# A change to a kernel

A Trainium2 kernel in Tile for eight cores. Each change is traced through the code before it is run; then its result is given, and at the end why.

## The inputs

From the reference program:

~~~python
D_MODEL = 1024
BATCH = 1
SEQ = 1024
DEPTH = 1
ATT_HEADS = 8
ATT_HEAD_DIM = 64
ATT_WIDTH = ATT_HEADS * ATT_HEAD_DIM
Q_BLOCK = 128
CONV_WIDTH = 512
CONV_TAPS = 31
SC_WIDTH = 512
SC_TAPS = 3
N_BRANCH = 3
_IN_SIZES = (ATT_WIDTH, ATT_WIDTH, ATT_WIDTH, ATT_HEADS,
             CONV_WIDTH, CONV_WIDTH, SC_WIDTH, SC_WIDTH, SC_WIDTH)
IN_COLS = sum(_IN_SIZES)
IN_SPLITS = [sum(_IN_SIZES[:i + 1]) for i in range(len(_IN_SIZES) - 1)]
N_EXPERTS = 32
N_GROUPS = 8
EXPERTS_PER_GROUP = N_EXPERTS // N_GROUPS
TOP_K = 2
EXPERT_FF = 512
DISPATCH_BLOCK = 256
DEEPNORM_ALPHA = (2 * DEPTH) ** 0.25
DEEPNORM_BETA = (8 * DEPTH) ** -0.25
LN_EPS = 1e-5
kernel_name = "fox_conformer_shortconv_grouped_moe_deepnorm"
_drawn_inputs = setup_float32
def setup_float32(seed: int = 0) -> dict:
    key = jax.random.key(0)
    ks = jax.random.split(key, 24)
    f32 = jnp.float32
    L, D = DEPTH, D_MODEL
    nrm = lambda k, shape: jax.random.normal(k, shape, f32)
    x = nrm(ks[0], (BATCH, SEQ, D))
    w_in = nrm(ks[1], (L, D, IN_COLS)) * D ** -0.5
    b_forget = 3.0 + 0.1 * nrm(ks[2], (L, ATT_HEADS))
    conv_w = nrm(ks[3], (L, CONV_TAPS, CONV_WIDTH)) * CONV_TAPS ** -0.5
    conv_b = 0.02 * nrm(ks[4], (L, CONV_WIDTH))
    conv_ln_g = 1.0 + 0.02 * nrm(ks[5], (L, CONV_WIDTH))
    conv_ln_b = 0.02 * nrm(ks[6], (L, CONV_WIDTH))
    sc_w = nrm(ks[7], (L, SC_TAPS, SC_WIDTH)) * SC_TAPS ** -0.5
    w_branch = nrm(ks[8], (L, N_BRANCH, ATT_WIDTH, D)) * (ATT_WIDTH ** -0.5 * DEEPNORM_BETA)
    w_gate = nrm(ks[9], (L, N_BRANCH, D, D)) * D ** -0.5
    b_gate = 0.02 * nrm(ks[10], (L, N_BRANCH, D))
    w_out = nrm(ks[11], (L, D, D)) * (D ** -0.5 * DEEPNORM_BETA)
    ln1_g = 1.0 + 0.02 * nrm(ks[12], (L, D))
    ln1_b = 0.02 * nrm(ks[13], (L, D))
    w_up = nrm(ks[14], (L, N_EXPERTS, D, 2 * EXPERT_FF)) * D ** -0.5
    w_down = nrm(ks[15], (L, N_EXPERTS, EXPERT_FF, D)) * (EXPERT_FF ** -0.5 * DEEPNORM_BETA)
    ln2_g = 1.0 + 0.02 * nrm(ks[16], (L, D))
    ln2_b = 0.02 * nrm(ks[17], (L, D))
    w_router = nrm(ks[18], (D, N_EXPERTS)) * D ** -0.5
    b_router = 0.01 * nrm(ks[19], (N_EXPERTS,))
    return {"x": x, "w_in": w_in, "b_forget": b_forget, "conv_w": conv_w,
            "conv_b": conv_b, "conv_ln_g": conv_ln_g, "conv_ln_b": conv_ln_b,
            "sc_w": sc_w, "w_branch": w_branch, "w_gate": w_gate, "b_gate": b_gate,
            "w_out": w_out, "ln1_g": ln1_g, "ln1_b": ln1_b, "w_up": w_up,
            "w_down": w_down, "ln2_g": ln2_g, "ln2_b": ln2_b,
            "w_router": w_router, "b_router": b_router}
def setup_float32(seed=0):
    import zlib
    import numpy as np
    out = dict(_drawn_inputs(seed))
    spreads = {}
    factors = {'b_forget': 34.808,
     'conv_b': 3.859,
     'conv_ln_g': 4.329,
     'conv_ln_b': 7.729,
     'b_gate': 5.446,
     'ln2_g': 8.203,
     'ln2_b': 8.23}
    for name, (base, spread) in spreads.items():
        noise = np.random.default_rng([zlib.crc32(name.encode()), seed]).standard_normal(out[name].shape)
        drawn = base * np.exp(spread * noise) if base else spread * noise
        out[name] = __import__('jax').numpy.asarray(drawn.astype(out[name].dtype))
    for name, factor in factors.items():
        out[name] = (out[name] * factor).astype(out[name].dtype)
    return out
def setup_inputs():
    return {k: jnp.asarray(v).astype(jnp.bfloat16) for k, v in setup_float32(0).items()}
~~~

## The kernel

This version passes the check below. Parts that the changes do not touch are left out, as marked.

~~~python
import concourse.bass as bass
import concourse.tile as tile
from concourse import mybir
BF = mybir.dt.bfloat16
F16 = mybir.dt.float16
F32 = mybir.dt.float32
AF = mybir.ActivationFunctionType
ALU = mybir.AluOpType
AX = mybir.AxisListType
A8 = ("core_a", "core_b", "hbm")
G = [list(range(8))]
ALPHA = 2.0 ** 0.25
# ... lines 13 to 18 stand in the diff
        "w_down": (None, A8, None, None),
        "w_gate": (None, None, None, A8),
        "b_gate": (None, None, A8),
        "conv_w": (None, None, A8),
        "conv_b": (None, A8),
        "sc_w": (None, None, A8),
        "b_forget": (None, A8),
    }
def kernel(tc, ins, outs):
    nc = tc.nc
    V, S, PE, GP, SY = nc.vector, nc.scalar, nc.tensor, nc.gpsimd, nc.sync
    pid = nc.sync.partition_id()
    with tc.sbuf_pool(name="big", bufs=1) as big, tc.sbuf_pool(name="sb", bufs=1) as sb, tc.psum_pool(name="pw", bufs=2) as pw, tc.psum_pool(name="pn", bufs=4) as pn, tc.sbuf_pool(name="tmp", bufs=2) as tp:
        def wide():
            return pw.tile([128, 1024], F32, name="wide", tag="wide")
# ... lines 34 to 98 stand in the diff
        GP.affine_select(ident[:], ones[:], pattern=[[-1, 128]], compare_op=ALU.is_equal, fill=0.0, base=0, channel_multiplier=1)
        nident = sb.tile([128, 128], BF, name="nident")
# ... lines 101 to 106 stand in the diff
        GP.affine_select(tris[:], ones[:], pattern=[[1, 128]], compare_op=ALU.is_gt, fill=0.0, base=0, channel_multiplier=-1)
        zero = sb.tile([128, 128], BF, name="zero")
        GP.memset(zero[:], 0.0)
        mS = sb.tile([128, 128], BF, name="mS")
        GP.affine_select(mS[:], zero[:], pattern=[[-1, 128]], compare_op=ALU.is_ge, fill=NEG, base=0, channel_multiplier=1)
        mT = sb.tile([128, 128], BF, name="mT")
        GP.affine_select(mT[:], zero[:], pattern=[[1, 128]], compare_op=ALU.is_ge, fill=NEG, base=0, channel_multiplier=-1)
        o512 = sb.tile([128, 128], BF, name="o512")
        GP.memset(o512[:], 1.0 / 512.0)
        rvc = sb.tile([31, 33], BF, name="rvc")
        GP.affine_select(rvc[:], ones[0:31, 0:33], pattern=[[1, 33]], compare_op=ALU.is_equal, fill=0.0, base=-31, channel_multiplier=1)
        rvs = sb.tile([3, 5], BF, name="rvs")
        GP.affine_select(rvs[:], ones[0:3, 0:5], pattern=[[1, 5]], compare_op=ALU.is_equal, fill=0.0, base=-3, channel_multiplier=1)
        io = sb.tile([128, 384], F32, name="io")
        GP.iota(io[:], pattern=[[1, 384]], base=0, channel_multiplier=0, allow_small_or_imprecise_dtypes=True)
        iob = sb.tile([128, 128], BF, name="iob")
        GP.iota(iob[:], pattern=[[1, 128]], base=0, channel_multiplier=0, allow_small_or_imprecise_dtypes=True)
        g8 = sb.tile([128, 8], F32, name="g8")
        GP.iota(g8[:], pattern=[[1, 8]], base=0, channel_multiplier=0, allow_small_or_imprecise_dtypes=True)
        r8 = sb.tile([128, 8], F32, name="r8")
# ... lines 127 to 170 stand in the diff
            V.tensor_copy(kT[0:64, h * 512:(h + 1) * 512], p[64:128, :])
        for h in range(2):
            p = narrow()
            pv = p[:, 0:260].rearrange("p (t c) -> p t c", t=4)
            for t in range(4):
                for k in range(8):
                    PE.matmul(pv[:, t], lhsT=xT[:, k, (4 * h + t) * 128:(4 * h + t + 1) * 128], rhs=wz[:, k, 448:513], start=(k == 0), stop=(k == 7))
            S.copy(vaug[:, 4 * h:4 * h + 4, 0:64], pv[:, :, 0:64])
            V.tensor_scalar(fz[:, 4 * h:4 * h + 4], pv[:, :, 64], bfb[:, 0:1], None, ALU.add)
        fa = sb.tile([128, 8], F32, name="fa")
        V.scalar_tensor_tensor(out=fa[:], in0=fz[:], scalar=-1.0, in1=fz[:], op0=ALU.mult, op1=ALU.max)
        fe = sb.tile([128, 8], F32, name="fe")
        S.activation(fe[:], fa[:], AF.Exp, scale=-1.0)
        fl = sb.tile([128, 8], F32, name="fl")
        S.activation(fl[:], fe[:], AF.Ln, bias=1.0)
        ls = sb.tile([128, 8], F32, name="ls")
        V.scalar_tensor_tensor(out=ls[:], in0=fz[:], scalar=0.0, in1=fl[:], op0=ALU.min, op1=ALU.subtract)
        cp = narrow()
        PE.matmul(cp[:, 0:8], lhsT=trif[:], rhs=ls[:], start=True, stop=False)
        for t in range(7):
            PE.matmul(cp[:, t + 1:8], lhsT=onesf[:], rhs=ls[:, t:t + 1].to_broadcast([128, 7 - t]), start=False, stop=(t == 6))
        nc3 = sb.tile([128, 8, 3], BF, name="nc3")
        cr = sb.tile([128, 8], F32, name="cr")
        cr2 = sb.tile([128, 8], F32, name="cr2")
        V.tensor_scalar(nc3[:, :, 0], cp[:, 0:8], -1.0, None, ALU.mult)
        V.scalar_tensor_tensor(out=cr[:], in0=cp[:, 0:8], scalar=-1.0, in1=nc3[:, :, 0], op0=ALU.mult, op1=ALU.subtract)
        V.tensor_copy(nc3[:, :, 1], cr[:])
        V.tensor_tensor(cr2[:], cr[:], nc3[:, :, 1], op=ALU.subtract)
        V.tensor_copy(nc3[:, :, 2], cr2[:])
        crow = wide()
# ... lines 201 to 210 stand in the diff
        for h in range(2):
            p = narrow()
            proj(128, 128, h, p[:])
            th = tp.tile([64, 512], F32, name="th", tag="t2k", bufs=3)
# ... lines 215 to 236 stand in the diff
            scc = tp.tile([64, 512], F32, name="scc", tag="t2k", bufs=3)
            S.copy(scc[:], p[64:128, :])
            for q in range(2):
                V.tensor_tensor(t2[q * 64:(q + 1) * 64, 1 + 256 * h:257 + 256 * h], p[0:64, q::2], scc[:, q::2], op=ALU.mult)
            p2 = narrow()
            proj(384, 64, h, p2[0:64, :])
            S.copy(scb[:, h * 512:(h + 1) * 512], p2[0:64, :])
# ... lines 244 to 256 stand in the diff
                sp = wide()
                n = (qt + 1) * 128
                for c0 in range(0, n, 512):
                    c1 = min(n, c0 + 512)
                    last = c1 == n
                    PE.matmul(sp[:, c0:c1], lhsT=qT[0:67, qt * 128:(qt + 1) * 128], rhs=kT[0:67, c0:c1], start=True, stop=not last)
                    if last:
                        PE.matmul(sp[:, n - 128:n], lhsT=ident[:], rhs=mS[:], start=False, stop=True)
                V.tensor_reduce(out=mcol[:, qt:qt + 1], in_=sp[:, 0:n], axis=AX.X, op=ALU.max)
                PE.matmul(mrow[96:97, (qt % 4) * 128:(qt % 4 + 1) * 128], lhsT=mcol[:, qt:qt + 1], rhs=nident[:], start=True, stop=True)
            V.tensor_copy(qT[96:97, h * 512:(h + 1) * 512], mrow[96:97, :])
            op = narrow()
            nk = 4 * h + 4
            for kt in range(nk):
                lo = max(0, kt * 128 - h * 512)
                sp = narrow()
                diag = kt >= 4 * h
                PE.matmul(sp[:, lo:512], lhsT=kT[0:97, kt * 128:(kt + 1) * 128], rhs=qT[0:97, h * 512 + lo:(h + 1) * 512], start=True, stop=not diag)
                if diag:
                    PE.matmul(sp[:, lo:lo + 128], lhsT=ident[:], rhs=mT[:], start=False, stop=True)
                pt = tp.tile([128, 512], F16, name="pt", bufs=3)
                S.activation(pt[:, lo:512], sp[:, lo:512], AF.Exp)
                PE.matmul(op[:, lo:512], lhsT=vaug[:, kt], rhs=pt[:, lo:512], start=(kt == 0), stop=(kt == nk - 1))
            rl = tp.tile([64, 512], F32, name="rl", tag="t2k", bufs=3)
# ... lines 281 to 286 stand in the diff
        for n in range(3):
            for h in range(2):
                p = narrow()
                for k in range(8):
# ... lines 291 to 299 stand in the diff
        V.tensor_scalar(clf[:], clb[:], 0.5, None, ALU.mult)
# ... lines 301 to 398 stand in the diff
        V.tensor_tensor(ge[:], ej, ei, op=ALU.is_ge)
        V.tensor_tensor(ge[:], ge[:], gt[:], op=ALU.subtract)
        V.tensor_tensor(ge[:], ge[:], L44[:].unsqueeze(1).to_broadcast([128, 8, 4, 4]), op=ALU.mult)
        V.tensor_tensor(ge[:], ge[:], gt[:], op=ALU.add)
        rk = small([128, 8, 4], "rk")
        V.tensor_reduce(out=rk[:], in_=ge[:], axis=AX.X, op=ALU.add)
        es = small([128, 8, 4], "es")
        V.scalar_tensor_tensor(out=es[:], in0=rk[:], scalar=1.5, in1=e[:], op0=ALU.is_lt, op1=ALU.mult)
        sg = small([128, 8], "sg")
        V.tensor_reduce(out=sg[:], in_=es[:], axis=AX.X, op=ALU.add)
        sm = small([128, 1], "sm")
        V.tensor_reduce(out=sm[:], in_=sg[:], axis=AX.X, op=ALU.max)
        oi = small([128, 8], "oi")
        V.scalar_tensor_tensor(out=oi[:], in0=sg[:], scalar=sm[:, 0:1], in1=r8[:], op0=ALU.is_equal, op1=ALU.mult)
        om = small([128, 1], "om")
        V.tensor_reduce(out=om[:], in_=oi[:], axis=AX.X, op=ALU.max)
        oh = small([128, 8], "oh")
        V.tensor_scalar(oh[:], oi[:], om[:, 0:1], None, ALU.is_equal)
        ohb = small([128, 8], "ohb", BF)
# ... lines 418 to 423 left out
        V.tensor_reduce(out=pos[:], in_=tmp8[:], axis=AX.X, op=ALU.add)
# ... lines 425 to 428 left out
        f2 = small([128, 1], "f2")
        V.tensor_scalar(f2[:], pos[:], 31.5, None, ALU.is_gt)
        V.tensor_tensor(f1[:], f1[:], f2[:], op=ALU.add)
        sid = small([128, 1], "sid")
        V.scalar_tensor_tensor(out=sid[:], in0=f1[:], scalar=112.0, in1=pos[:], op0=ALU.mult, op1=ALU.add)
        V.tensor_tensor(sid[:], sid[:], gid16[:], op=ALU.add)
        rsm = small([128, 1], "rsm")
        V.reciprocal(rsm[:], sm[:])
        wsel = small([128, 8, 4], "wsel")
        V.tensor_tensor(wsel[:], es[:], oh[:].unsqueeze(2).to_broadcast([128, 8, 4]), op=ALU.mult)
        w4 = small([128, 4], "w4")
        V.tensor_reduce(out=w4[:], in_=wsel[:].rearrange("p g j -> p j g"), axis=AX.X, op=ALU.add)
        V.tensor_scalar(w4[:], w4[:], rsm[:, 0:1], None, ALU.mult)
        x1w = small([128, 8], "x1w", BF)
        V.tensor_copy(x1w[:, 0:4], w4[:])
        V.tensor_tensor(x1w[:, 4:8], w4[:], x1w[:, 0:4], op=ALU.subtract)
        P = sb.tile([128, NF * 128], BF, name="P")
        V.tensor_scalar(P[:], io[:], sid[:, 0:1], None, ALU.is_equal)
        PT = sb.tile([128, NF, 128], BF, name="PT")
        ptp = narrow(BF, 1024)
# ... lines 449 to 472 stand in the diff
        epv = ep[:, 0:NF * 4].rearrange("p (f j) -> p f j", f=NF)
        PE.matmul(epv, lhsT=tris[:], rhs=mk[:], start=True, stop=False)
        for f in range(NF - 1):
            PE.matmul(epv[:, f + 1:NF, :], lhsT=ones[:], rhs=mk[:, f:f + 1, :].to_broadcast([128, NF - 1 - f, 4]), start=False, stop=(f == NF - 2))
        epos = small([128, NF, 4], "epos")
        V.scalar_tensor_tensor(out=epos[:], in0=epv, scalar=1.0, in1=mk[:], op0=ALU.add, op1=ALU.mult)
        V.tensor_scalar(epos[:], epos[:], -1.0, None, ALU.add)
        Sel = big.tile([128, NF, 4, C], BF, name="Sel", offset=143872)
        SelW = big.tile([128, NF, 4, C], BF, name="SelW", offset=146944)
        for f in range(NF):
            for j in range(4):
                V.tensor_scalar(Sel[:, f, j], iob[:], epos[:, f, j:j + 1], None, ALU.is_equal)
        for f in range(NF):
            for j in range(4):
                GP.tensor_scalar(SelW[:, f, j], Sel[:, f, j], wv[:, f, j:j + 1], None, ALU.mult)
        xg = big.tile([128, 8, 4 * C], BF, name="xg", offset=106752)
        for k in range(8):
            p = narrow()
            for f in range(NF):
                PE.matmul(p[:], lhsT=xr[:, f, k * 128:(k + 1) * 128], rhs=Sel[:, f].rearrange("p j c -> p (j c)"), start=(f == 0), stop=(f == NF - 1))
# ... lines 493 to 497 left out
        for f in range(NF):
            pt = narrow(BF, 1024)
# ... lines 500 to 503 left out
        for j in range(4):
# ... lines 505 to 509 left out
            for ft in range(4):
                for k in range(8):
                    PE.matmul(pav[:, ft], lhsT=wu[j][:, k, ft * 128:(ft + 1) * 128], rhs=xg[:, k, j * C:(j + 1) * C], start=(k == 0), stop=(k == 7))
            sl = tp.tile([128, 512], F32, name="sl", tag="t2k", bufs=3)
            S.activation(sl[:], pg[:], AF.Silu)
            hT = tp.tile([128, 4, C], BF, name="hT")
            V.tensor_tensor(hT[:].rearrange("p a c -> p (a c)"), sl[:], pa[:], op=ALU.mult)
            p = wide()
            for h in range(2):
                for ft in range(4):
                    PE.matmul(p[:, h * 512:(h + 1) * 512], lhsT=hT[:, ft], rhs=wd[j][:, ft, h * 512:(h + 1) * 512], start=(ft == 0), stop=(ft == 3))
            S.copy(yj[j][:, 0:512], p[:, 0:512])
            V.tensor_copy(yj[j][:, 512:1024], p[:, 512:1024])
        ys = big.tile([128, NF, 1024], BF, name="ys", offset=137728)
        for f in range(NF):
            p = wide()
            for h in range(2):
                for j in range(4):
                    PE.matmul(p[:, h * 512:(h + 1) * 512], lhsT=MT[:, j, f], rhs=yj[j][:, h * 512:(h + 1) * 512], start=(j == 0), stop=(j == 3))
# ... lines 529 to 543 stand in the diff
            cc.wait_inc(cc.sems[0], inc, acquire=[oa[:]])
        for t in range(8):
            (SY if t % 2 == 0 else S).dma_start(out=outs[0][0, t * 128:(t + 1) * 128, :], in_=oa[:, t])
~~~

## The check

Each version is built for the chip and then run in the instruction-level simulator with its race detector on. The run must end, and the outputs must be finite and agree with the reference within bounds. A version can fail by a data race, a semaphore race, a deadlock, NaN or inf, wrong values, a read of memory that it has not written, or a refusal by the build. The simulator fills memory that was never written with NaN and refuses most reads of bytes that still belong to an earlier tile. Tile gives a tile its slot at its first write; tiles of one tag take their slots in the order in which the code first writes them, while other ready work may be reordered; a deadlock over slots is found when the kernel is built.

## Change 1, to the kernel above

~~~diff
--- before.py
+++ after.py
@@ -13,6 +13,7 @@
 EPS = 1e-5
 NF = 3
 NEG = -1e30
+SYNC = mybir.DependencyInfo(mybir.DependencyClass.Sync, mybir.DependencyReason.DATA)
 def input_shard_spec():
     return {
         "w_up": (None, A8, None, None),
@@ -34,65 +35,81 @@
         def narrow(dt=F32, n=512):
             return pn.tile([128, n], dt, name="nar", tag="nar")
         wz = big.tile([128, 8, 513], BF, name="wz", offset=65536)
-        xn = big.tile([128, 8, 1024], BF, name="xn", offset=49152)
+        xn = [big.tile([128, 4, 1024], BF, name=f"xn{i}", offset=49152 + 8192 * i) for i in range(2)]
         def ldw(c0, off, n=64):
             return SY.dma_start(out=wz[:, :, c0:c0 + n], in_=ins["w_in"][0, :, bass.ds(off + pid * n, n)].rearrange("(p k) c -> p k c", k=8))
         x = ins["x"]
+        def ldx(t):
+            S.dma_start(out=xn[t // 4][:, t % 4], in_=x[0, t * 128:(t + 1) * 128, :])
+        cw = sb.tile([31, 64], BF, name="cw")
+        sw = sb.tile([3, 64], BF, name="sw")
+        cbb = sb.tile([128, 1], BF, name="cbb")
+        bfb = sb.tile([128, 1], BF, name="bfb")
+        bgb = sb.tile([128, 3], BF, name="bgb")
+        wg = big.tile([128, 3, 8, 128], BF, name="wg", offset=131328)
         for t in range(4):
-            S.dma_start(out=xn[:, t], in_=x[0, t * 128:(t + 1) * 128, :])
+            ldx(t)
         ldw(0, 0)
         ldw(64, 512)
+        for t in range(4, 8):
+            ldx(t)
         ldw(448, 1024)
         ldw(512, 1536, 1)
-        for t in range(4, 8):
-            S.dma_start(out=xn[:, t], in_=x[0, t * 128:(t + 1) * 128, :])
         ldw(128, 1544)
         ldw(192, 2056)
+        S.dma_start(out=bfb[:], in_=ins["b_forget"][0:1, 0:1].to_broadcast([128, 1]))
+        S.dma_start(out=cw[:], in_=ins["conv_w"][0])
+        S.dma_start(out=sw[:], in_=ins["sc_w"][0])
+        S.dma_start(out=cbb[0:64], in_=ins["conv_b"][0, :].rearrange("(p o) -> p o", o=1))
+        S.dma_start(out=cbb[64:128], in_=ins["conv_b"][0, :].rearrange("(p o) -> p o", o=1))
+        S.dma_start(out=bgb[:], in_=ins["b_gate"][0].rearrange("n p -> p n"))
         ldw(256, 3080)
         ldw(320, 3592)
         ldw(384, 2568)
-        cw = sb.tile([31, 64], BF, name="cw")
-        S.dma_start(out=cw[:], in_=ins["conv_w"][0])
-        sw = sb.tile([3, 64], BF, name="sw")
-        S.dma_start(out=sw[:], in_=ins["sc_w"][0])
-        cbb = sb.tile([128, 1], BF, name="cbb")
-        S.dma_start(out=cbb[0:64], in_=ins["conv_b"][0, :].rearrange("(p o) -> p o", o=1))
-        S.dma_start(out=cbb[64:128], in_=ins["conv_b"][0, :].rearrange("(p o) -> p o", o=1))
-        bfb = sb.tile([128, 1], BF, name="bfb")
-        S.dma_start(out=bfb[:], in_=ins["b_forget"][0:1, 0:1].to_broadcast([128, 1]))
-        bgb = sb.tile([128, 3], BF, name="bgb")
-        S.dma_start(out=bgb[:], in_=ins["b_gate"][0].rearrange("n p -> p n"))
+        for n in range(3):
+            SY.dma_start(out=wg[:, n], in_=ins["w_gate"][0, n].rearrange("(p k) c -> p k c", k=8))
         cgb = sb.tile([128, 4], BF, name="cgb")
-        S.dma_start(out=cgb[:], in_=ins["conv_ln_g"][0, :].rearrange("(k p) -> p k", p=128))
+        SY.dma_start(out=cgb[:], in_=ins["conv_ln_g"][0, :].rearrange("(k p) -> p k", p=128))
         clb = sb.tile([128, 4], BF, name="clb")
-        S.dma_start(out=clb[:], in_=ins["conv_ln_b"][0, :].rearrange("(k p) -> p k", p=128))
-        wg = big.tile([128, 3, 8, 128], BF, name="wg", offset=131328)
-        for n in range(3):
-            S.dma_start(out=wg[:, n], in_=ins["w_gate"][0, n].rearrange("(p k) c -> p k c", k=8))
+        SY.dma_start(out=clb[:], in_=ins["conv_ln_b"][0, :].rearrange("(k p) -> p k", p=128))
+        chain = []
+        def paced(out, in_, after=None):
+            d = SY.dma_start(out=out, in_=in_)
+            if after is not None:
+                tc.add_manual_dep(d.ins, after.ins.name, SYNC, reason="pace")
+            if len(chain) >= 3:
+                tc.add_manual_dep(d.ins, chain[-3].ins.name, SYNC, reason="pace")
+            chain.append(d)
+            return d
         wb = big.tile([128, 3, 4, 1024], BF, name="wb", offset=106752)
         for n in (1, 2, 0):
-            SY.dma_start(out=wb[:, n], in_=ins["w_branch"][0, n].rearrange("(k p) c -> p k c", p=128))
+            for i in range(2):
+                paced(wb[:, n, 2 * i:2 * i + 2], ins["w_branch"][0, n, 256 * i:256 * i + 256].rearrange("(k p) c -> p k c", p=128))
         wo = big.tile([128, 8, 1024], BF, name="wo", offset=90368)
-        for i in range(2):
-            SY.dma_start(out=wo[:, 4 * i:4 * i + 4], in_=ins["w_out"][0, 512 * i:512 * i + 512].rearrange("(k p) c -> p k c", p=128))
+        for i in range(4):
+            paced(wo[:, 2 * i:2 * i + 2], ins["w_out"][0, 256 * i:256 * i + 256].rearrange("(k p) c -> p k c", p=128))
         xo = sb.tile([128, 1024], BF, name="xo")
-        SY.dma_start(out=xo[:], in_=x[0, bass.ds(pid * 128, 128), :])
+        paced(xo[:], x[0, bass.ds(pid * 128, 128), :])
         lnv = {}
-        for nm in ("ln1_g", "ln1_b", "ln2_g", "ln2_b"):
+        for nm in ("ln1_g", "ln1_b"):
             t_ = sb.tile([128, 1024], BF, name=nm, tag="ln" + nm[-1])
             SY.dma_start(out=t_[:], in_=ins[nm][0:1, :].to_broadcast([128, 1024]))
             lnv[nm] = t_
+        gcb = sb.tile([128, 2, 8], BF, name="gcb")
+        for i, nm in enumerate(("ln1_g", "ln1_b")):
+            SY.dma_start(out=gcb[:, i], in_=ins[nm][0, :].rearrange("(k p) -> p k", p=128))
         wr = sb.tile([128, 8, 32], BF, name="wr")
         SY.dma_start(out=wr[:], in_=ins["w_router"][:, :].rearrange("(k p) e -> p k e", p=128))
         br_ = sb.tile([1, 32], BF, name="br_")
         SY.dma_start(out=br_[:], in_=ins["b_router"][:].rearrange("(o e) -> o e", o=1))
         wu, wd = {}, {}
-        def load_moe(j):
+        def load_moe(j, after=None):
             wu[j] = big.tile([128, 8, 1024], BF, name=f"wu{j}", offset=(0, 24576, 49152, 73984)[j])
             wd[j] = big.tile([128, 4, 1024], BF, name=f"wd{j}", offset=(16384, 40960, 65536, 90368)[j])
-            for hf in range(2):
-                SY.dma_start(out=wu[j][:, 4 * hf:4 * hf + 4], in_=ins["w_up"][0, j, 512 * hf:512 * hf + 512].rearrange("(k p) f -> p k f", p=128))
-            SY.dma_start(out=wd[j][:], in_=ins["w_down"][0, j].rearrange("(k p) f -> p k f", p=128))
+            for q in range(4):
+                paced(wu[j][:, 2 * q:2 * q + 2], ins["w_up"][0, j, 256 * q:256 * q + 256].rearrange("(k p) f -> p k f", p=128), after)
+            for q in range(2):
+                paced(wd[j][:, 2 * q:2 * q + 2], ins["w_down"][0, j, 256 * q:256 * q + 256].rearrange("(k p) f -> p k f", p=128), after)
         ones = sb.tile([128, 128], BF, name="ones")
         GP.memset(ones[:], 1.0)
         ident = sb.tile([128, 128], BF, name="ident")
@@ -101,6 +118,8 @@
         V.tensor_scalar(nident[:], ident[:], -1.0, None, ALU.mult)
         onesf = sb.tile([128, 128], F32, name="onesf")
         GP.memset(onesf[:], 1.0)
+        identf = sb.tile([128, 128], F32, name="identf")
+        GP.affine_select(identf[:], onesf[:], pattern=[[-1, 128]], compare_op=ALU.is_equal, fill=0.0, base=0, channel_multiplier=1)
         trif = sb.tile([128, 128], F32, name="trif")
         GP.affine_select(trif[:], onesf[:], pattern=[[1, 128]], compare_op=ALU.is_ge, fill=0.0, base=0, channel_multiplier=-1)
         tris = sb.tile([128, 128], BF, name="tris")
@@ -127,44 +146,42 @@
         GP.iota(r8[:], pattern=[[-1, 8]], base=8, channel_multiplier=0, allow_small_or_imprecise_dtypes=True)
         L44 = sb.tile([128, 4, 4], F32, name="L44")
         GP.affine_select(L44[:], onesf[:, 0:16].rearrange("p (a b) -> p a b", a=4), pattern=[[1, 4], [-1, 4]], compare_op=ALU.is_gt, fill=0.0, base=0, channel_multiplier=0)
-        mhalf = sb.tile([128, 128], F32, name="mhalf")
+        mhalf = sb.tile([128, 1], F32, name="mhalf")
         GP.memset(mhalf[:], -0.5)
         xT = big.tile([128, 8, 1024], BF, name="xT", offset=73984)
-        for t in range(8):
-            pt = narrow(BF, 1024)
-            ptv = pt[:].rearrange("p (k f) -> p k f", k=8)
-            for k in range(8):
-                PE.transpose(ptv[:, k], xn[:, t, k::8], ident[:])
-            if t % 2 == 0:
-                V.tensor_copy(xT[:, :, t * 128:(t + 1) * 128], ptv)
-            else:
-                S.copy(xT[:, :, t * 128:(t + 1) * 128], ptv)
-        def conv_mats(w, rv, n, name):
-            p = narrow()
-            PE.matmul(p[0:64, 0:n], lhsT=w[:], rhs=rv[:, 1:n + 1], start=True, stop=True)
-            PE.matmul(p[64:128, 0:n], lhsT=w[:], rhs=rv[:, 0:n], start=True, stop=True)
-            sc_ = sb.tile([128, n], BF, name=name + "s")
-            V.tensor_copy(sc_[:], p[:, 0:n])
-            L = sb.tile([128, n // 2, 2, 64], BF, name=name)
-            GP.tensor_tensor(L[:].rearrange("p m q c -> p (m q) c"), id2[:].unsqueeze(1).to_broadcast([128, n, 64]), sc_[:].unsqueeze(2).to_broadcast([128, n, 64]), op=ALU.mult)
-            return L
-        id2 = sb.tile([128, 64], BF, name="id2")
-        GP.tensor_tensor(id2[:], ident[:, 0:64], ident[:, 64:128], op=ALU.add)
-        Lc = conv_mats(cw, rvc, 32, "Lc")
-        Ls = conv_mats(sw, rvs, 4, "Ls")
+        def xtrans(h):
+            for t in range(4 * h, 4 * h + 4):
+                pt = narrow(BF, 1024)
+                ptv = pt[:].rearrange("p (k f) -> p k f", k=8)
+                for k in range(8):
+                    PE.transpose(ptv[:, k], xn[h][:, t % 4, k::8], ident[:])
+                if t % 2 == 0:
+                    V.tensor_copy(xT[:, :, t * 128:(t + 1) * 128], ptv)
+                else:
+                    S.copy(xT[:, :, t * 128:(t + 1) * 128], ptv)
+        xtrans(0)
         def proj(c0, m, h, out):
             for k in range(8):
                 PE.matmul(out, lhsT=wz[:, k, c0:c0 + m], rhs=xT[:, k, h * 512:(h + 1) * 512], start=(k == 0), stop=(k == 7))
-        qT = big.tile([128, 1024], BF, name="qT", offset=24576)
-        kT = big.tile([128, 1024], BF, name="kT", offset=26624)
+        def exchange(dst, src, pattern):
+            with tc.collective(replica_groups=G, shared_outs=[dst], sems=1) as cc:
+                inc = cc.remote_dma_broadcast_einops(dst, src, remote_sem=cc.sems[0], rearrange=pattern)
+                return cc.wait_inc(cc.sems[0], inc, acquire=[dst])
+        A2A = "R p S f -> S p R f"
+        def s8(t_):
+            return t_[:].rearrange("p (s f) -> p s f", s=8)
+        qT = big.tile([128, 1024], BF, name="qT", offset=49152)
+        kT = big.tile([128, 1024], BF, name="kT", offset=51200)
         GP.memset(qT[64:128, :], 0.0)
         GP.memset(kT[64:128, :], 0.0)
         GP.memset(qT[64:67, :], 1.0)
         GP.memset(kT[96:97, :], 1.0)
-        vaug = big.tile([128, 8, 128], BF, name="vaug", offset=28672)
+        vaug = big.tile([128, 8, 128], BF, name="vaug", offset=53248)
         GP.memset(vaug[:, :, 64:128], 1.0)
         fz = sb.tile([128, 8], F32, name="fz")
         for h in range(2):
+            if h == 1:
+                xtrans(1)
             p = narrow()
             proj(0, 128, h, p[:])
             S.activation(qT[0:64, h * 512:(h + 1) * 512], p[0:64, :], AF.Copy, scale=0.125)
@@ -201,10 +218,22 @@
         for t in range(8):
             PE.matmul(crow[64:67, t * 128:(t + 1) * 128], lhsT=nc3[:, t, :], rhs=ident[:], start=True, stop=True)
         V.tensor_copy(kT[64:67, :], crow[64:67, :])
-        load_moe(0)
-        u2 = big.tile([128, 527], BF, name="u2", offset=30720)
+        def conv_mats(w, rv, n, name):
+            p = narrow()
+            PE.matmul(p[0:64, 0:n], lhsT=w[:], rhs=rv[:, 1:n + 1], start=True, stop=True)
+            PE.matmul(p[64:128, 0:n], lhsT=w[:], rhs=rv[:, 0:n], start=True, stop=True)
+            sc_ = sb.tile([128, n], BF, name=name + "s")
+            V.tensor_copy(sc_[:], p[:, 0:n])
+            L = sb.tile([128, n // 2, 2, 64], BF, name=name, tag="LX" if n == 32 else "LS")
+            GP.tensor_tensor(L[:].rearrange("p m q c -> p (m q) c"), id2[:].unsqueeze(1).to_broadcast([128, n, 64]), sc_[:].unsqueeze(2).to_broadcast([128, n, 64]), op=ALU.mult)
+            return L
+        id2 = sb.tile([128, 64], BF, name="id2")
+        GP.tensor_tensor(id2[:], ident[:, 0:64], ident[:, 64:128], op=ALU.add)
+        Lc = conv_mats(cw, rvc, 32, "Lc")
+        Ls = conv_mats(sw, rvs, 4, "Ls")
+        u2 = big.tile([128, 527], BF, name="u2", offset=24576)
         GP.memset(u2[:, 0:15], 0.0)
-        t2 = big.tile([128, 513], BF, name="t2", offset=32000)
+        t2 = big.tile([128, 513], BF, name="t2", offset=26624)
         GP.memset(t2[:, 0:1], 0.0)
         cbf = sb.tile([128, 1], F32, name="cbf")
         V.tensor_copy(cbf[:], cbb[:])
@@ -215,22 +244,15 @@
             S.activation(th[:], p[64:128, :], AF.Tanh, scale=0.5)
             for q in range(2):
                 V.scalar_tensor_tensor(out=u2[q * 64:(q + 1) * 64, 15 + 256 * h:15 + 256 * h + 256], in0=th[:, q::2], scalar=1.0, in1=p[0:64, q::2], op0=ALU.add, op1=ALU.mult)
-        usend = big.tile([64, 1024], BF, name="usend", offset=37888)
+        usend = big.tile([64, 1024], BF, name="usend", offset=32768)
         cps = narrow()
         for m in range(16):
             PE.matmul(cps[:], lhsT=Lc[:, m].rearrange("p q c -> p (q c)"), rhs=u2[:, 15 - m:527 - m], start=(m == 0), stop=(m == 15))
         for q in range(2):
             S.activation(usend[:, q::2], cps[q * 64:(q + 1) * 64, :], AF.Identity, bias=cbf[q * 64:(q + 1) * 64, :], scale=0.5)
-        def exchange(dst, src, pattern):
-            with tc.collective(replica_groups=G, shared_outs=[dst], sems=1) as cc:
-                inc = cc.remote_dma_broadcast_einops(dst, src, remote_sem=cc.sems[0], rearrange=pattern)
-                cc.wait_inc(cc.sems[0], inc, acquire=[dst])
-        A2A = "R p S f -> S p R f"
-        def s8(t_):
-            return t_[:].rearrange("p (s f) -> p s f", s=8)
         urecv = big.tile([64, 8, 128], BF, name="urecv", offset=57344)
         exchange(urecv[:], s8(usend), A2A)
-        scb = big.tile([64, 1024], F32, name="scb", offset=33792)
+        scb = big.tile([64, 1024], F32, name="scb", offset=28672)
         for h in range(2):
             p = narrow()
             proj(256, 128, h, p[:])
@@ -244,13 +266,13 @@
         sps = narrow()
         for m in range(2):
             PE.matmul(sps[:], lhsT=Ls[:, m].rearrange("p q c -> p (q c)"), rhs=t2[:, 1 - m:513 - m], start=(m == 0), stop=(m == 1))
-        ssend = big.tile([64, 1024], BF, name="ssend", offset=39936)
+        ssend = big.tile([64, 1024], BF, name="ssend", offset=34816)
         for q in range(2):
             V.tensor_tensor(ssend[:, q::2], sps[q * 64:(q + 1) * 64, :], scb[:, q::2], op=ALU.mult)
         srecv = big.tile([64, 8, 128], BF, name="srecv", offset=59392)
         exchange(srecv[:], s8(ssend), A2A)
         mcol = sb.tile([128, 8], BF, name="mcol")
-        asend = big.tile([64, 1024], BF, name="asend", offset=41984)
+        asend = big.tile([64, 1024], BF, name="asend", offset=55296)
         for h in range(2):
             mrow = narrow()
             for qt in range(4 * h, 4 * h + 4):
@@ -281,6 +303,7 @@
             V.reciprocal(rl[:], op[64:128, :])
             V.tensor_tensor(asend[:, h * 512:(h + 1) * 512], op[0:64, :], rl[:], op=ALU.mult)
         arecv = big.tile([64, 8, 128], BF, name="arecv", offset=61440)
+        exchange(arecv[:], s8(asend), A2A)
         bgf = sb.tile([128, 3], F32, name="bgf")
         V.tensor_scalar(bgf[:], bgb[:], 0.5, None, ALU.mult)
         gsend = big.tile([128, 8, 3, 128], F16, name="gsend", offset=137728)
@@ -291,9 +314,27 @@
                     PE.matmul(p[:], lhsT=wg[:, n, k], rhs=xT[:, k, h * 512:(h + 1) * 512], start=(k == 0), stop=(k == 7))
                 S.activation(gsend[:, 4 * h:4 * h + 4, n, :], p[:].rearrange("p (s f) -> p s f", s=4), AF.Tanh, bias=bgf[:, n:n + 1], scale=0.5)
         grecv = big.tile([128, 8, 3, 128], F16, name="grecv", offset=143872)
-        exchange(grecv[:].rearrange("p s n f -> p s (n f)"), gsend[:].rearrange("p s n f -> p s (n f)"), A2A)
-        exchange(arecv[:], s8(asend), A2A)
+        gw = exchange(grecv[:].rearrange("p s n f -> p s (n f)"), gsend[:].rearrange("p s n f -> p s (n f)"), A2A)
+        load_moe(0)
         load_moe(1)
+        gcf = sb.tile([128, 2, 8], F32, name="gcf")
+        GP.tensor_copy(gcf[:], gcb[:])
+        wrg = sb.tile([128, 8, 32], F32, name="wrg")
+        wrb = sb.tile([128, 8, 32], F32, name="wrb")
+        GP.tensor_tensor(wrg[:], wr[:], gcf[:, 0].unsqueeze(2).to_broadcast([128, 8, 32]), op=ALU.mult)
+        GP.tensor_tensor(wrb[:], wr[:], gcf[:, 1].unsqueeze(2).to_broadcast([128, 8, 32]), op=ALU.mult)
+        brf = sb.tile([1, 32], F32, name="brf")
+        GP.tensor_copy(brf[:], br_[:])
+        cpp = narrow()
+        for k in range(8):
+            PE.matmul(cpp[:, 0:32], lhsT=onesf[:], rhs=wrg[:, k], start=(k == 0), stop=(k == 7))
+        for k in range(8):
+            PE.matmul(cpp[:, 32:64], lhsT=onesf[:], rhs=wrb[:, k], start=(k == 0), stop=False)
+        PE.matmul(cpp[:, 32:64], lhsT=onesf[0:1, :], rhs=brf[:], start=False, stop=True)
+        cgB = sb.tile([128, 32], F32, name="cgB")
+        cbB = sb.tile([128, 32], F32, name="cbB")
+        V.tensor_copy(cgB[:], cpp[:, 0:32])
+        V.tensor_copy(cbB[:], cpp[:, 32:64])
         cgf = sb.tile([128, 4], F32, name="cgf")
         V.tensor_scalar(cgf[:], cgb[:], 0.5, None, ALU.mult)
         clf = sb.tile([128, 4], F32, name="clf")
@@ -301,98 +342,119 @@
         mp = narrow()
         for r in range(8):
             PE.matmul(mp[:, 0:128], lhsT=o512[0:64, :], rhs=urecv[:, r], start=(r == 0), stop=(r == 7))
-        xc = big.tile([128, 4, 128], F32, name="xc", offset=49152)
+        xc = big.tile([128, 4, 128], F32, name="xc", offset=65536)
         for q in range(2):
             V.tensor_tensor(xc[q * 64:(q + 1) * 64], urecv[:, q::2, :], mp[0:64, 0:128].unsqueeze(1).to_broadcast([64, 4, 128]), op=ALU.subtract)
         sq = sb.tile([128, 4, 128], BF, name="sq")
         S.activation(sq[:], xc[:], AF.Square)
         vp = narrow()
         for i in range(4):
-            PE.matmul(vp[:, 0:128], lhsT=o512[:], rhs=sq[:, i], start=(i == 0), stop=(i == 3))
-        ve = sb.tile([128, 128], F32, name="ve")
-        V.tensor_scalar(ve[:], vp[:, 0:128], EPS, None, ALU.add)
-        rs = sb.tile([128, 128], F32, name="rs")
+            PE.matmul(vp[:, 0:1], lhsT=sq[:, i], rhs=o512[:, 0:1], start=(i == 0), stop=(i == 3))
+        ve = sb.tile([128, 1], F32, name="ve")
+        V.tensor_scalar(ve[:], vp[:, 0:1], EPS, None, ALU.add)
+        rs = sb.tile([128, 1], F32, name="rs")
         GP.tensor_tensor(rs[:], ve[:], mhalf[:], op=ALU.pow)
-        xh = big.tile([128, 4, 128], F32, name="xh", offset=51200)
-        V.tensor_tensor(xh[:], xc[:], rs[:].unsqueeze(1).to_broadcast([128, 4, 128]), op=ALU.mult)
-        zc = big.tile([128, 4, 128], F32, name="zc", offset=53248)
+        dg = sb.tile([128, 128], F32, name="dg")
+        V.tensor_scalar(dg[:], identf[:], rs[:, 0:1], None, ALU.mult)
+        rp = narrow()
+        PE.matmul(rp[:, 0:128], lhsT=onesf[:], rhs=dg[:], start=True, stop=True)
+        xh = big.tile([128, 4, 128], F32, name="xh", offset=67584)
+        V.tensor_tensor(xh[:], xc[:], rp[:, 0:128].unsqueeze(1).to_broadcast([128, 4, 128]), op=ALU.mult)
+        zc = big.tile([128, 4, 128], F32, name="zc", offset=69632)
         for i in range(4):
             V.tensor_scalar(zc[:, i], xh[:, i], cgf[:, i:i + 1], clf[:, i:i + 1], ALU.mult, ALU.add)
-        tz = big.tile([128, 4, 128], F32, name="tz", offset=55296)
+        tz = big.tile([128, 4, 128], F32, name="tz", offset=71680)
         S.activation(tz[:], zc[:], AF.Tanh)
         brk = [sb.tile([128, 4, 128], BF, name=f"brk{n}") for n in range(3)]
         V.scalar_tensor_tensor(out=brk[1][:], in0=tz[:], scalar=1.0, in1=zc[:], op0=ALU.add, op1=ALU.mult)
         for n, r in ((2, srecv), (0, arecv)):
             for q in range(2):
                 V.tensor_copy(brk[n][q * 64:(q + 1) * 64], r[:, q::2, :])
+        mgb = sb.tile([128, 8, 128], BF, name="mgb", tag="ml")
         mg = sb.tile([128, 8, 128], F32, name="mg", tag="M4")
-        mgb = sb.tile([128, 8, 128], BF, name="mgb", tag="ml")
-        for i, n in enumerate((1, 2, 0)):
-            p = wide()
-            pv = p[:].rearrange("p (c f) -> p c f", c=8)
-            for ct in range(8):
-                for k in range(4):
-                    PE.matmul(pv[:, ct], lhsT=wb[:, n, k, ct * 128:(ct + 1) * 128], rhs=brk[n][:, k], start=(k == 0), stop=(k == 3))
-            if i == 0:
-                V.scalar_tensor_tensor(out=mg[:], in0=grecv[:, :, n, :], scalar=1.0, in1=pv, op0=ALU.add, op1=ALU.mult)
-            else:
-                tm = tp.tile([128, 8, 128], F32, name="tm", bufs=1)
-                V.scalar_tensor_tensor(out=tm[:], in0=grecv[:, :, n, :], scalar=1.0, in1=pv, op0=ALU.add, op1=ALU.mult)
-                if i == 1:
-                    GP.tensor_tensor(mg[:], mg[:], tm[:], op=ALU.add)
+        wp = wide()
+        w2 = wide()
+        parts = {1: [wp[:, 0:512], wp[:, 512:1024]], 2: [w2[:, 0:512], w2[:, 512:1024]], 0: [narrow()[:] for _ in range(2)]}
+        parts = {n: [q.rearrange("p (c f) -> p c f", c=4) for q in v] for n, v in parts.items()}
+        for n in (1, 2, 0):
+            for c in range(2):
+                for ct in range(4):
+                    c0 = (4 * c + ct) * 128
+                    for k in range(4):
+                        PE.matmul(parts[n][c][:, ct], lhsT=wb[:, n, k, c0:c0 + 128], rhs=brk[n][:, k], start=(k == 0), stop=(k == 3))
+        for n in (1, 2):
+            for c in range(2):
+                sl_ = slice(4 * c, 4 * c + 4)
+                if n == 1:
+                    V.scalar_tensor_tensor(out=mg[:, sl_], in0=grecv[:, sl_, n, :], scalar=1.0, in1=parts[n][c], op0=ALU.add, op1=ALU.mult)
                 else:
-                    V.tensor_tensor(mgb[:], mg[:], tm[:], op=ALU.add)
-        hp = wide()
-        for h in range(2):
-            for k in range(8):
-                PE.matmul(hp[:, h * 512:(h + 1) * 512], lhsT=mgb[:, k], rhs=wo[:, k, h * 512:(h + 1) * 512], start=(k == 0), stop=(k == 7))
-        load_moe(2)
-        load_moe(3)
-        def layer_norm(y, g, b, out, tag, eps):
-            st = sb.tile([128, 2, 6], F32, name="st" + tag)
+                    tm = tp.tile([128, 4, 128], F32, name="tm")
+                    V.scalar_tensor_tensor(out=tm[:], in0=grecv[:, sl_, n, :], scalar=1.0, in1=parts[n][c], op0=ALU.add, op1=ALU.mult)
+                    GP.tensor_tensor(mg[:, sl_], mg[:, sl_], tm[:], op=ALU.add)
+        for c in range(2):
+            sl_ = slice(4 * c, 4 * c + 4)
+            tm = tp.tile([128, 4, 128], F32, name="tm")
+            V.scalar_tensor_tensor(out=tm[:], in0=grecv[:, sl_, 0, :], scalar=1.0, in1=parts[0][c], op0=ALU.add, op1=ALU.mult)
+            V.tensor_tensor(mgb[:, sl_], mg[:, sl_], tm[:], op=ALU.add)
+        hp = [narrow() for _ in range(2)]
+        for c in range(2):
             for h in range(2):
-                V.bn_stats(st[:, h], y[:, h * 512:(h + 1) * 512])
+                for k in range(4 * c, 4 * c + 4):
+                    PE.matmul(hp[h][:], lhsT=mgb[:, k], rhs=wo[:, k, h * 512:(h + 1) * 512], start=(k == 0), stop=(k == 7))
+        load_moe(2, gw)
+        def small(shape, name, dt=F32):
+            return sb.tile(shape, dt, name=name)
+        def stats(st, tag, eps):
             mv = sb.tile([128, 2], F32, name="mv" + tag)
             V.bn_aggr(mv[:], st[:].rearrange("p a b -> p (a b)"))
             ve_ = sb.tile([128, 1], F32, name="ve" + tag)
             V.tensor_scalar(ve_[:], mv[:, 1:2], eps, None, ALU.add)
             rs_ = sb.tile([128, 1], F32, name="rs" + tag)
-            GP.tensor_tensor(rs_[:], ve_[:], mhalf[:, 0:1], op=ALU.pow)
-            V.tensor_scalar(y, y, mv[:, 0:1], rs_[:, 0:1], ALU.subtract, ALU.mult)
-            V.tensor_tensor(y, y, g[:], op=ALU.mult)
-            V.tensor_tensor(out, y, b[:], op=ALU.add)
+            GP.tensor_tensor(rs_[:], ve_[:], mhalf[:], op=ALU.pow)
+            return mv, rs_
         y1 = sb.tile([128, 1024], F32, name="y1", tag="Y4")
-        V.scalar_tensor_tensor(out=y1[:], in0=xo[:], scalar=2.0 * ALPHA, in1=hp[:], op0=ALU.mult, op1=ALU.add)
-        x1 = sb.tile([128, 1024], F32, name="x1")
-        layer_norm(y1[:], lnv["ln1_g"], lnv["ln1_b"], x1[:], "a", 4.0 * EPS)
+        y1T = sb.tile([128, 8, 128], F32, name="y1T", tag="M4")
+        sta = sb.tile([128, 2, 6], F32, name="sta")
+        lp = narrow()
+        raw = lp[:, 0:32]
+        for h in range(2):
+            hs = slice(h * 512, (h + 1) * 512)
+            V.scalar_tensor_tensor(out=y1[:, hs], in0=xo[:, hs], scalar=2.0 * ALPHA, in1=hp[h][:], op0=ALU.mult, op1=ALU.add)
+            V.bn_stats(sta[:, h], y1[:, hs])
+            pt = narrow()
+            for k in range(4):
+                PE.transpose(pt[:, k * 128:(k + 1) * 128], y1[:, (4 * h + k) * 128:(4 * h + k + 1) * 128], identf[:])
+            S.copy(y1T[:, 4 * h:4 * h + 4], pt[:].rearrange("p (k f) -> p k f", k=4))
+            for k in range(4 * h, 4 * h + 4):
+                PE.matmul(raw, lhsT=y1T[:, k], rhs=wrg[:, k], start=(k == 0), stop=(k == 7))
+        mv1, rs1 = stats(sta, "a", 4.0 * EPS)
+        t32 = small([128, 32], "t32")
+        lgt = small([128, 32], "lgt")
+        nmu = small([128, 1], "nmu")
+        V.tensor_scalar(nmu[:], mv1[:, 0:1], -1.0, None, ALU.mult)
+        V.scalar_tensor_tensor(out=t32[:], in0=cgB[:], scalar=nmu[:, 0:1], in1=raw, op0=ALU.mult, op1=ALU.add)
+        V.scalar_tensor_tensor(out=lgt[:], in0=t32[:], scalar=rs1[:, 0:1], in1=cbB[:], op0=ALU.mult, op1=ALU.add)
+        lg = lgt[:]
+        x1 = sb.tile([128, 1024], F32, name="x1", tag="LX")
         x1h = sb.tile([128, 1024], BF, name="x1h")
-        S.copy(x1h[:], x1[:])
-        x1l = sb.tile([128, 1024], BF, name="x1l", tag="ml")
-        V.tensor_tensor(x1l[:], x1[:], x1h[:], op=ALU.subtract)
-        x1T = sb.tile([128, 2, 8, 128], BF, name="x1T", tag="M4")
-        for i, src in enumerate((x1h, x1l)):
-            pt = narrow(BF, 1024)
-            ptv = pt[:].rearrange("p (k f) -> p k f", k=8)
-            for k in range(8):
-                PE.transpose(ptv[:, k], src[:, k * 128:(k + 1) * 128], ident[:])
-            if i == 0:
-                S.copy(x1T[:, i], ptv)
-            else:
-                V.tensor_copy(x1T[:, i], ptv)
-        lp = narrow()
-        lg = lp[:, 0:32]
-        for i in range(2):
-            for k in range(8):
-                PE.matmul(lg, lhsT=x1T[:, i, k], rhs=wr[:, k], start=(i == 0 and k == 0), stop=False)
-        PE.matmul(lg, lhsT=ones[0:1, :], rhs=br_[:], start=False, stop=True)
-        def small(shape, name, dt=F32):
-            return sb.tile(shape, dt, name=name)
+        def x1_half(h):
+            hs = slice(h * 512, (h + 1) * 512)
+            u_ = tp.tile([128, 512], F32, name="u_", tag="t2k", bufs=3)
+            S.activation(u_[:], y1[:, hs], AF.Identity, bias=nmr[:, 0:1], scale=rs1[:, 0:1])
+            GP.tensor_tensor(u_[:], u_[:], lnv["ln1_g"][:, hs], op=ALU.mult)
+            GP.tensor_tensor(x1[:, hs], u_[:], lnv["ln1_b"][:, hs], op=ALU.add)
+            S.copy(x1h[:, hs], x1[:, hs])
+        nmr = small([128, 1], "nmr")
+        V.tensor_tensor(nmr[:], nmu[:], rs1[:], op=ALU.mult)
+        x1_half(0)
+        x1_half(1)
         nmx = small([128, 1], "nmx")
         V.tensor_reduce(out=nmx[:], in_=lg, axis=AX.X, op=ALU.max, negate=True)
         e = small([128, 8, 4], "e")
         S.activation(e[:].rearrange("p g j -> p (g j)"), lg, AF.Exp, bias=nmx[:, 0:1])
-        ej = e[:].unsqueeze(2).to_broadcast([128, 8, 4, 4])
-        ei = e[:].unsqueeze(3).to_broadcast([128, 8, 4, 4])
+        lg3 = lg.rearrange("p (g j) -> p g j", g=8)
+        ej = lg3.unsqueeze(2).to_broadcast([128, 8, 4, 4])
+        ei = lg3.unsqueeze(3).to_broadcast([128, 8, 4, 4])
         gt = small([128, 8, 4, 4], "gt")
         V.tensor_tensor(gt[:], ej, ei, op=ALU.is_gt)
         ge = small([128, 8, 4, 4], "ge")
@@ -449,24 +511,30 @@
         for f in range(NF):
             PE.transpose(ptp[:, f * 128:(f + 1) * 128], P[:, f * 128:(f + 1) * 128], ident[:])
         V.tensor_copy(PT[:].rearrange("p f t -> p (f t)"), ptp[:, 0:NF * 128])
-        XW = 1032
-        xs = big.tile([128, NF, XW], BF, name="xs", offset=123136)
+        ws = sb.tile([128, NF, 8], BF, name="ws")
+        p2 = narrow()
+        for f in range(NF):
+            PE.matmul(p2[:, 8 * f:8 * f + 8], lhsT=P[:, f * 128:(f + 1) * 128], rhs=x1w[:], start=True, stop=True)
+        V.tensor_copy(ws[:].rearrange("p f c -> p (f c)"), p2[:, 0:8 * NF])
+        wrv = sb.tile([128, NF, 8], BF, name="wrv")
+        SLOTS = "R (S p) f -> S (R p) f"
+        exchange(wrv[:].rearrange("p f c -> p (f c)"), ws[:].rearrange("p f c -> p (f c)"), SLOTS)
+        xs = big.tile([128, NF, 1024], BF, name="xs", offset=123136)
         for f in range(NF):
             p = wide()
-            p2 = narrow()
             for h in range(2):
                 PE.matmul(p[:, h * 512:(h + 1) * 512], lhsT=P[:, f * 128:(f + 1) * 128], rhs=x1h[:, h * 512:(h + 1) * 512], start=True, stop=True)
-            PE.matmul(p2[:, 0:8], lhsT=P[:, f * 128:(f + 1) * 128], rhs=x1w[:], start=True, stop=True)
-            if f % 2 == 0:
-                S.copy(xs[:, f, 0:1024], p[:])
-            else:
-                V.tensor_copy(xs[:, f, 0:1024], p[:])
-            V.tensor_copy(xs[:, f, 1024:1032], p2[:, 0:8])
-        xr = big.tile([128, NF, XW], BF, name="xr", offset=131328)
-        exchange(xr[:].rearrange("p f c -> p (f c)"), xs[:].rearrange("p f c -> p (f c)"), "R (S p) f -> S (R p) f")
+            S.copy(xs[:, f, 0:512], p[:, 0:512])
+            V.tensor_copy(xs[:, f, 512:1024], p[:, 512:1024])
+        xr = big.tile([128, NF, 1024], BF, name="xr", offset=131328)
+        xw = exchange(xr[:].rearrange("p f c -> p (f c)"), xs[:].rearrange("p f c -> p (f c)"), SLOTS)
+        for nm in ("ln2_g", "ln2_b"):
+            lnv[nm] = sb.tile([128, 1024], BF, name=nm, tag="ln" + nm[-1])
+            paced(lnv[nm][:], ins[nm][0:1, :].to_broadcast([128, 1024]), xw)
+        load_moe(3, xw)
         C = 128
         wv = small([128, NF, 4], "wv")
-        V.tensor_tensor(wv[:], xr[:, :, 1024:1028], xr[:, :, 1028:1032], op=ALU.add)
+        V.tensor_tensor(wv[:], wrv[:, :, 0:4], wrv[:, :, 4:8], op=ALU.add)
         mk = small([128, NF, 4], "mk", BF)
         V.tensor_scalar(mk[:], wv[:], 0.0, None, ALU.is_gt)
         ep = narrow()
@@ -529,15 +597,22 @@
             S.copy(ys[:, f, 0:512], p[:, 0:512])
             V.tensor_copy(ys[:, f, 512:1024], p[:, 512:1024])
         yr = big.tile([128, NF, 1024], BF, name="yr", offset=98560)
-        exchange(yr[:].rearrange("p f c -> p (f c)"), ys[:].rearrange("p f c -> p (f c)"), "R (S p) f -> S (R p) f")
-        fp = wide()
-        for h in range(2):
+        exchange(yr[:].rearrange("p f c -> p (f c)"), ys[:].rearrange("p f c -> p (f c)"), SLOTS)
+        fp = [narrow() for _ in range(2)]
+        y2 = sb.tile([128, 1024], F32, name="y2", tag="Y4")
+        stb = sb.tile([128, 2, 6], F32, name="stb")
+        for h in range(2):
+            hs = slice(h * 512, (h + 1) * 512)
             for f in range(NF):
-                PE.matmul(fp[:, h * 512:(h + 1) * 512], lhsT=PT[:, f], rhs=yr[:, f, h * 512:(h + 1) * 512], start=(f == 0), stop=(f == NF - 1))
-        y2 = sb.tile([128, 1024], F32, name="y2", tag="Y4")
-        V.scalar_tensor_tensor(out=y2[:], in0=x1[:], scalar=ALPHA, in1=fp[:], op0=ALU.mult, op1=ALU.add)
+                PE.matmul(fp[h][:], lhsT=PT[:, f], rhs=yr[:, f, hs], start=(f == 0), stop=(f == NF - 1))
+            V.scalar_tensor_tensor(out=y2[:, hs], in0=x1[:, hs], scalar=ALPHA, in1=fp[h][:], op0=ALU.mult, op1=ALU.add)
+            V.bn_stats(stb[:, h], y2[:, hs])
+        mv2, rs2 = stats(stb, "b", EPS)
         ob = big.tile([128, 1024], BF, name="ob", offset=104704)
-        layer_norm(y2[:], lnv["ln2_g"], lnv["ln2_b"], ob[:], "b", EPS)
+        for h in range(2):
+            hs = slice(h * 512, (h + 1) * 512)
+            V.scalar_tensor_tensor(out=y2[:, hs], in0=y2[:, hs], scalar=mv2[:, 0:1], in1=lnv["ln2_g"][:, hs], op0=ALU.subtract, op1=ALU.mult)
+            V.scalar_tensor_tensor(out=ob[:, hs], in0=y2[:, hs], scalar=rs2[:, 0:1], in1=lnv["ln2_b"][:, hs], op0=ALU.mult, op1=ALU.add)
         oa = big.tile([128, 8, 1024], BF, name="oa", offset=0)
         with tc.collective(replica_groups=G, shared_outs=[oa[:]], sems=1) as cc:
             inc = cc.remote_dma_broadcast_einops(oa[:], ob[:], remote_sem=cc.sems[0], repeat="R p f -> S p R f")
~~~

### Trace

**Step 1. The diff in order.**
- `SYNC` constant added. `xn` becomes two 8192-byte tiles at 49152 and 57344; `ldx`; small loads move; `wg` loads move to the SY queue.
- `paced`: manual deps for wb, wo, xo and MoE loads. ln2 loads are postponed. `gcb` new.
- `identf` new, `mhalf` shrunk to [128,1].
- `xtrans(h)` split. qT/kT/vaug move to 49152/51200/53248; `exchange` moves up and returns the wait.
- conv_mats moves after crow; tags LX, LS; u2, t2, usend, scb, ssend, asend get new offsets.
- The arecv exchange moves before the gates; `gw` kept; load_moe(0) moves after it.
- wrg and wrb precomputed; cgB and cbB precomputed through bank `cpp`.
- conv LN: variance as [128,1], rebroadcast through `dg`/`rp`; xc..tz move to 65536..73728.
- Branch sums in wp, w2 and two narrow banks; hp as two narrow banks.
- Router on y1 through fp32 transposes; x1 on S and GP; comparisons on logits.
- Weights exchanged apart (ws/wrv); xs/xr 1024 wide; ln2 and load_moe(3) after `xw`; final LN in halves.

**Step 2. Offsets.** xn0 is 49152..57344, xn1 is 57344..65536. qT and kT take 2048 each, vaug 8·128·2 = 2048 to 55296, asend 2048 to 57344. All lie inside xn0. Could they be written before xn0 is read? `xtrans(0)` precedes `GP.memset(qT[64:128, :], 0.0)` in trace order, so the write waits on those transposes. xn1 is read by `xtrans(1)` at h = 1, while urecv, srecv and arecv (57344, 59392, 61440) are written only by later exchanges.

u2 24576+1054, t2 26624+1026, scb 28672..32768, usend 32768..34816, ssend ..36864 are disjoint. wu1 (24576..40960) covers them and is now traced after the gate exchange, after their last reads. wu0 and wd0 occupy 0..24576, unused before.

**Step 3. wz region.** wz is 8·513·2 = 8208 bytes, 65536..73744; xT begins at 73984. xc, xh, zc, tz are 2048 each and end at 73728. The last wz read, `proj(384, 64, h, p2[0:64, :])`, comes earlier in the code. wd2 on the same bytes is traced after brk[1] reads tz. wu2 (49152..65536) is traced after the brk copies that read arecv and srecv. wu3 covers xT, last read by the gates; wd3 covers half of wo, last read by hp. Nothing live is overlaid.

**Step 4. Remote writes.** Could a peer write urecv while this core still reads xn1? The exchange names `shared_outs=[dst]`, and the collective has ready signals that its peers wait for. xr on wg's bytes and yr on wo's use the same call. wrv is a fresh sb tile whose contents come only from the exchange.

**Step 5. Pacing.** With three in the chain, the fourth load depends on `chain[-3]`, the first: wb n=2 half 1 waits on n=1 half 0. All such targets are earlier instructions. `load_moe(2, gw)` depends on the gate wait, traced earlier; `load_moe(3, xw)` on the xr wait. Does any producer of gw sit behind those loads on SY? The producing exchange and its inputs wg, xT and bgb are all issued earlier. Every edge points back in the code, so no cycle is seen, if `add_manual_dep` makes its first argument wait on the named one. The return value of `cc.wait_inc` must have `.ins`; that builder is not printed.

**Step 6. Half projections.** At h = 0 proj reads xT columns 0..511, written by t = 0..3 of `xtrans(0)`. At h = 1 it reads 512..1023, written by t = 4..7. V work at h = 0 uses the same half. `xn[h][:, t % 4, k::8]` matches `xn[t // 4][:, t % 4]`.

**Step 7. Conv LN.** vp[t,0] = Σ_i Σ_p sq[p,i,t]/512; lhsT is [128,128], rhs [128,1], so output partitions are tokens. rs[t] is per partition; dg = diag(rs); rp[p,t] = Σ_q dg[q,t] = rs[t]. Both matmul operands are fp32. `xh` takes one PSUM tensor input, as the Trainium skill's PSUM page requires for VectorE. The values are those of the old broadcast form.

**Step 8. PSUM banks and slots.** pw uses 4 banks, pn 4. wp and w2 fill pw; parts[0] takes two narrow slots. Each `ct` group opens and closes before the next in its bank; `start` clears bits, not data, as the PSUM page states, so finished columns stay.

Narrow order afterwards is hp0, hp1, pt(h=0), lp, pt(h=1). The fifth needs a slot: hp0 is freed by y1's first half, which precedes the second transpose set and does not depend on it. hp1 waits only on mgb, whose reads free parts[0]. No cycle.

hp0 and hp1 are open together at c = 0, in separate banks; k = 0 starts and k = 7 stops each. `raw` stays open across the h = 1 transposes; these write another bank, pt, so its bits are not cleared. cpp: columns 0..31 close at k = 7 before 32..63 start in the bank, and nothing is added to 0..31 later.

**Step 9. Router algebra.** y1T[:,k] has feature k·128+p on partition p; wr and gcb use the same "(k p)" split. raw = Σ y1·g·w. t32 = −mu·Σg·w + raw; lgt = t32·rs + Σb·w + br. That equals x1·w + b. The last cpp matmul has K = 1: onesf[0:1,:] and brf [1,32], both fp32. The fp32 transposes write fp32 PSUM with `identf`, so output and input dtype agree. Comparing logits instead of e keeps the order, as exp is monotone. lg is SBUF, so ej and ei add no PSUM operand.

**Step 10. x1 and tags.** u_ = rs·y1 + nmr with nmr = −mu·rs, assigned before either `x1_half` call. GP touches u_, lnv and x1, all SBUF. LX: Lc (16·2·64·2 = 4096) then x1 (4096); cps reads Lc before. M4: mg 4096, y1T 4096; y1 follows hp, which follows mgb's read of mg. ln tags: ln2 tiles are first written after the GP reads of ln1. tm is 2 × 2048, as the old 4096. sb growth (identf, wrg, wrb, dg) is offset by x1 joining LX and small ve, rs, mhalf, so space shrinks.

**Step 11. Token exchange.** p2 columns 8f..8f+7: f = 0 0..7, f = 1 8..15, f = 2 16..23, each a closed group. One copy gives ws [128,24]. "R (S p) f -> S (R p) f" splits 128 into 8·16 as for xs, so wrv rows pair with xr rows. `wv` adds columns 0:4 and 4:8, the old 1024:1032. xs copies cover 0..511 and 512..1023. Printed readers of xr stop at column 1024; lines 493-497 are left out.

**Step 12. Final LN.** y2 halves are complete before `stats(stb, "b", EPS)`. (y2 − mu)·g, then ·rs + b, equals the old order. ob is fully written before its broadcast; fp has one PSUM input per V instruction.

**Step 13. Weighing.** No printed line yields a certain fault. The riskiest new access is qT on xn0's bytes, closed by `xtrans(0)` standing before `GP.memset(qT[64:128, :], 0.0)`. What remains is the unseen `wait_inc` return and manual dependency direction; a mismatch there would surface at the build. The forecast is a pass.

Verdict before the run: it passes the check (chance of passing: 83 in 100).

### Result

The version passed the check.

## Why change 1 passed

A near version deadlocked:

~~~text
concourse.bass_interp.DeadlockException: Deadlock detected!
Tile wu2_781 (needed by I-783, InstDMACopy from kernel.py::77) is waiting for a slot of tag 'offset=49152 bytes=16384 bufs=1 align_bytes=32' of pool 'big' (bufs=1); live tiles on the bytes of that tag's free slots: urecv_502.
If tiles on the same bytes must be live at the same time, give one of them other bytes, for example with offset= or a larger ring window.
Core 0, ins I-786, InstDMACopy from kernel.py::77 deadlocked waiting for instruction I-783, InstDMACopy from kernel.py::77 to complete in instruction I-786
[cut]
~~~

From that version to this one:

~~~diff
--- before.py
+++ after.py
@@ -318,5 +318,4 @@
         load_moe(0)
         load_moe(1)
-        load_moe(2, gw)
         gcf = sb.tile([128, 2, 8], F32, name="gcf")
         GP.tensor_copy(gcf[:], gcb[:])
@@ -403,4 +402,5 @@
                 for k in range(4 * c, 4 * c + 4):
                     PE.matmul(hp[h][:], lhsT=mgb[:, k], rhs=wo[:, k, h * 512:(h + 1) * 512], start=(k == 0), stop=(k == 7))
+        load_moe(2, gw)
         def small(shape, name, dt=F32):
             return sb.tile(shape, dt, name=name)
~~~

The near version breaks at the position of `load_moe(2, gw)`. Its `wu2` takes 49152 to 65536, over `urecv` at 57344. Its `wd2` takes 65536 to 73728, over `xc`, `xh`, `zc` and `tz`. In this version the call stands after the `hp` matmuls. The last reads of `urecv` (`mp` and the subtraction into `xc`), of `srecv` and `arecv`, and of `tz` into `brk[1]` are all earlier in the code, so the slot waits of `wu2` and `wd2` on these tiles point backwards.

In the near version the call followed `load_moe(1)`, ahead of those reads. The message says `wu2_781`, needed by I-783, waits for bytes on which `urecv_502` is live. I-786 waits for I-783, which fits `chain[-3]`: likely the fourth `wu2` load behind the first.

The message does not print the closing edge. Likely `xc`, now first written after `wd2` in the code, could not get its bytes. `wd2` was chained behind `wu2`, `wu2` waited for `urecv`, and the last reader of `urecv` writes `xc`. That only `urecv` is named fits this: the copies of `srecv` and `arecv` into `brk` do not need `xc`.

One rule behind it, that a tile waits for the bytes of a live one, comes from the message.

On a chip. No chip run of this version is shown, and a pass in the simulator leaves that open.

The trace in hindsight. The forecast was right. Step 3 decided it: `wd2` "is traced after brk[1] reads tz" and `wu2` after the `brk` copies. It treated this as overlaying, and did not name the deadlock that the position prevents.

Step 5's "Every edge points back in the code, so no cycle is seen" weighed only the manual edges. Those also point back in the near version, which deadlocked; slot waits had to be counted.

Step 8 is false in "hp1 waits only on mgb": its matmuls also read `wo`. Step 13 names `qT` on `xn0` as the riskiest access and does not name the position of `load_moe(2, gw)`, which the near run shows can deadlock the build.

The pass settles that the return of `wait_inc` has the `.ins` that step 5 left open, and I-786 waiting for I-783 fits the direction that step 5 assumed for `add_manual_dep`. Step 4's peer ordering rested on collective code not printed, and step 11 noted that lines 493-497 are left out.

To carry over. When a paced load into a fixed offset is moved, list every tile on its bytes and on the bytes of loads chained behind it, and check that the last use of each one first written before the load waits neither for the load nor for a tile first written after one of these loads on that one's bytes. A last use that stands before the load in the code is enough when everything it waits for, slots included, also stands before the load.
